# A change to a kernel

A Trainium2 kernel in raw Bass. Each change is traced through the code before it is run; then its result is given, and at the end why.

## The inputs

From the reference program:

~~~python
D_MODEL = 2048
BATCH = 1
SEQ = 256
DEPTH = 1
N_MEM = 256
MEM_HEADS = 4
MEM_HD = 256
BRANCH_WIDTH = 1024
MEM_WIDTH = MEM_HEADS * MEM_HD
HG_HEADS = 8
HG_DK = 128
HG_DV = 128
HG_WIDTH = HG_HEADS * HG_DK
HG_CHUNK = 64
MLA_HEADS = 8
MLA_Q_RANK = 512
MLA_KV_RANK = 512
MLA_NOPE = 128
MLA_ROPE = 64
MLA_V = 128
MLA_QK = MLA_NOPE + MLA_ROPE
MLA_WIDTH = MLA_HEADS * MLA_V
ROPE_THETA = 10000.0
Q_BLOCK = 128
N_BRANCH = 3
D_FF = -(-8 * D_MODEL // (3 * 256)) * 256
ALPHA = (2.0 * DEPTH) ** 0.25
BETA = (8.0 * DEPTH) ** -0.25
LN_EPS = 1e-5
RMS_EPS = 1e-6
IN_SPLITS = (HG_WIDTH, HG_WIDTH, HG_WIDTH, HG_WIDTH, HG_WIDTH,
             MLA_Q_RANK, MLA_KV_RANK, MLA_ROPE, MEM_WIDTH, N_BRANCH * D_MODEL)
IN_WIDTH = sum(IN_SPLITS)
kernel_name = "hybrid_hgrn2_mla_memory_deepnorm_encoder"
_drawn_inputs = setup_inputs
def setup_inputs(seed: int = 0) -> dict:
    key = jax.random.key(seed)
    ks = jax.random.split(key, 24)
    f32 = jnp.float32
    L = DEPTH
    def nrm(k, shape, scale):
        return jax.random.normal(k, shape, f32) * scale
    def gain(k, shape):
        return 1.0 + 0.02 * jax.random.normal(k, shape, f32)
    return {
        "x": nrm(ks[0], (BATCH, SEQ, D_MODEL), 1.0),
        "mem": nrm(ks[1], (BATCH, N_MEM, D_MODEL), 1.0),
        "positions": jnp.tile(jnp.arange(SEQ, dtype=jnp.int32)[None, :], (BATCH, 1)),
        "ln_emb_g": gain(ks[2], (D_MODEL,)),
        "ln_emb_b": nrm(ks[3], (D_MODEL,), 0.02),
        "hgrn_lb_logits": nrm(ks[4], (2, DEPTH + 1, HG_WIDTH), 0.5),
        "w_in": nrm(ks[5], (L, D_MODEL, IN_WIDTH), D_MODEL ** -0.5),
        "hgrn_norm_g": gain(ks[6], (L, HG_DV)),
        "mla_g_cq": gain(ks[7], (L, MLA_Q_RANK)),
        "mla_g_ckv": gain(ks[8], (L, MLA_KV_RANK)),
        "mla_w_uq": nrm(ks[9], (L, MLA_Q_RANK, MLA_HEADS * MLA_QK), MLA_Q_RANK ** -0.5),
        "mla_w_ukv": nrm(ks[10], (L, MLA_KV_RANK, MLA_HEADS * (MLA_NOPE + MLA_V)), MLA_KV_RANK ** -0.5),
        "mem_w_kv": nrm(ks[11], (L, D_MODEL, 2 * MEM_WIDTH), D_MODEL ** -0.5),
        "w_branch": nrm(ks[12], (L, N_BRANCH, BRANCH_WIDTH, D_MODEL), BETA * BRANCH_WIDTH ** -0.5),
        "w_o": nrm(ks[13], (L, D_MODEL, D_MODEL), BETA * D_MODEL ** -0.5),
        "ln1_g": gain(ks[14], (L, D_MODEL)),
        "ln1_b": nrm(ks[15], (L, D_MODEL), 0.02),
        "w_ffn_gate": nrm(ks[16], (L, D_MODEL, D_FF), D_MODEL ** -0.5),
        "w_ffn_up": nrm(ks[17], (L, D_MODEL, D_FF), D_MODEL ** -0.5),
        "w_ffn_down": nrm(ks[18], (L, D_FF, D_MODEL), BETA * D_FF ** -0.5),
        "ln2_g": gain(ks[19], (L, D_MODEL)),
        "ln2_b": nrm(ks[20], (L, D_MODEL), 0.02),
    }
def setup_inputs(seed=0):
    import zlib
    import numpy as np
    out = dict(_drawn_inputs(seed))
    spreads = {}
    factors = {'mem': 3.369,
     'ln_emb_b': 2.709,
     'hgrn_lb_logits': 8.0,
     'hgrn_norm_g': 177.424,
     'mla_g_cq': 8.0,
     'mla_g_ckv': 8.0,
     'mla_w_uq': 3.732,
     'mla_w_ukv': 3.011,
     'mem_w_kv': 3.171,
     'ln1_g': 2.673,
     'ln2_g': 24.731,
     'ln2_b': 24.382,
     'ln1_b': 6.073}
    for name, (base, spread) in spreads.items():
        noise = np.random.default_rng([zlib.crc32(name.encode()), seed]).standard_normal(out[name].shape)
        drawn = base * np.exp(spread * noise) if base else spread * noise
        out[name] = __import__('jax').numpy.asarray(drawn.astype(out[name].dtype))
    for name, factor in factors.items():
        out[name] = (out[name] * factor).astype(out[name].dtype)
    return out
~~~

## The kernel

This version passes the check below. Parts that the changes do not touch are left out, as marked.

~~~python
from contextlib import ExitStack
import numpy as np
import concourse.bass as bass
from concourse import mybir
F32 = mybir.dt.float32
F32R = mybir.dt.float32r
I32 = mybir.dt.int32
ALU = mybir.AluOpType
ACT = mybir.ActivationFunctionType
P = 128
D = 2048
T = 256
TT = T // P
KD = D // P
BW = 1024
NB = BW // P
RANK = 512
KR = RANK // P
HEADS = 8
NOPE, ROPE, VD = 128, 64, 128
HALF = ROPE // 2
# ... lines 22 to 26 left out
SQ = 32
QUADS = P // SQ
# ... lines 29 to 40 left out
FIRST = {}
PIECES = 0
for _name, _count in PHASES:
    FIRST[_name] = PIECES
# ... lines 45 to 59 left out
U_KM, U_VM, U_GATES = 0, 4, 8
# ... lines 61 to 77 left out
HALF_PIECE = PIECE // 2
# ... lines 79 to 81 left out
MEM_PARTS = [slice(4 * c, 4 * c + 4) for c in range(4)]
EXTRA = 4
W_O_ORDER = [(0, 0), (0, 1), (1, 0), (1, 1), (0, 2), (0, 3), (1, 2), (1, 3)] + [(c, q) for c in (2, 3) for q in range(4)]
UNITS = U_GATES + 24
STATS_SLOT, NORM_SLOT = 6, 8
CONST_SLOT = 16
FOUR_BLOCKS = [FIRST["uq_nope"], FIRST["uq_nope"] + 1, FIRST["uq_rope"], FIRST["uk"], FIRST["uk"] + 1]
LN_SLOT = 11
HG_SLOT, HG_STEPS, PAIRS = FIRST["i_hg"] + 1, 12, 4
# ... lines 91 to 97 stand in the diff
        self.c, self.i, self.step = c, i, step
    def __add__(self, k):
        return Nth(self.c + k, self.i, self.step)
    def at(self, m):
        assert self.step % m == 0
        return self.c % m
    def over(self, m):
        assert self.step % m == 0
        return self.c // m if self.i is None else self.i * (self.step // m) + self.c // m
    def value(self):
        return self.over(1)
def hg_count(pair, step):
    return 11 * pair + (step if step < 10 else 10)
def encoder_program(nc, stream, mem_t, x, pos, ln_rows, lb_logits, hg_gain, c_gains, inv_freq, identity, level_masks,
                    head_mask, out):
    scratch = nc.dram_tensor("scratch", (UNITS, P, 512), F32, kind="Internal").ap()
# ... lines 114 to 120 left out
    def at(name, kb, shape, dt=F32):
        return nc.alloc_sbuf_tensor_at(name, [P] + shape, dt, offset=base + int(kb * KB))
# ... lines 123 to 136 left out
    prob_t = at("prob_t", 100.5, [2, T])
# ... lines 138 to 154 left out
    hg_rs = at("hg_rs", 154, [2, T])
    tot_fw = at("tot_fw", 156, [2, T])
    tot_bw = at("tot_bw", 158, [2, T])
# ... lines 158 to 167 stand in the diff
    c_tok = at("c_tok", 180, [2, TT, RANK])
    k_rope = at("k_rope", 180, [2, T])
    v_mla = at("v_mla", 188, [TT, BW])
    c_hi = at("c_hi", 196, [2 * KR, T], F32R)
    c_lo = at("c_lo", 204, [2 * KR, T], F32R)
    ym_hi = at("ym_hi", 196, [NB, T], F32R)
    ym_lo = at("ym_lo", 204, [NB, T], F32R)
    yc_hi = at("yc_hi", 160, [NB, T], F32R)
    yc_lo = at("yc_lo", 168, [NB, T], F32R)
# ... lines 177 to 183 left out
    c_sq = at("c_sq", 136, [RANK])
    rope_x = at("rope_x", 212, [4, T])
    rope_swapped = at("rope_swapped", 216, [4, T])
# ... lines 187 to 192 stand in the diff
    h_tok = at("h_tok", 104, [TT, D])
    ln0_rows = at("ln0_rows", 120, [2, D])
    c_blocks = at("c_blocks", 148, [2, TT * QUADS, P])
# ... lines 196 to 236 left out
    with ExitStack() as ctx:
        pair = [ctx.enter_context(nc.psum_tensor(f"pair{i}", [P, 2, 512], F32)) for i in range(2)]
        side = [ctx.enter_context(nc.psum_tensor(f"side{i}", [P, 512], F32)) for i in range(4)]
        def sem(name):
            return ctx.enter_context(nc.semaphore(name))
# ... lines 242 to 282 left out
        c_scaled = sem("c_scaled")
        rows_blocked = sem("rows_blocked")
        rows_out = sem("rows_out")
# ... lines 286 to 297 stand in the diff
        hg_mult = sem("hg_mult")
        hg_taken = sem("hg_taken")
        hg_square_h = sem("hg_square_h")
# ... lines 301 to 303 left out
        hg_gated = sem("hg_gated")
        yh_h = sem("yh_h")
        yh_l = sem("yh_l")
# ... lines 307 to 314 stand in the diff
        p_blocked = sem("p_blocked")
        p_out = sem("p_out")
        p_in = sem("p_in")
        pt_done = sem("pt_done")
        valued = sem("valued")
        y_h = sem("y_h")
        y_l = sem("y_l")
# ... lines 322 to 366 left out
        def slices(land):
            return land.rearrange("p (s k j) -> p k s j", k=4, j=SQ)
        def squared(tokens):
            return tokens.rearrange("p k (s j) -> p k s j", j=SQ)
# ... lines 371 to 414 left out
            return pair[GROUP["ffn"] % 2][:, t, :]
        def plain_pair():
# ... lines 417 to 422 stand in the diff
        def hg_at(n, later):
            k = n - later - HG_SLOT
            return divmod(k, HG_STEPS) if 0 <= k < HG_STEPS * PAIRS else None
        @block.sync
        def _(sp):
# ... lines 428 to 451 left out
            def load(n):
                if n.c >= 4 and not extra(n) and not ahead(n):
                    after_extra = n.i is None and 0 <= n.c - FIRST["ffn"] < EXTRA
                    sp.wait_ge(piece_used, (n + (-3 - EXTRA if after_extra else -3)).value())
                part = columns_of_two(n)
                if part is None:
                    j = n.c - FIRST["w_o"]
                    c = FIRST["w_o"] + 4 * W_O_ORDER[j][0] + W_O_ORDER[j][1] if 0 <= j < 16 else n.c
                    src, dst = stream[c] if n.i is None else stream[bass.ds(n.value(), 1)]\
                        .rearrange("o p c -> p (o c)"), raw_of(n)
                else:
                    src, dst = part, raw_of(n).rearrange("p (h c) -> p h c", h=2)
                sp.dma_start(dst, src).then_inc(landed(n)[0], 16)
            def carry_prob(n):
                u = unit_at(n, 6)
                if u is not None:
                    sp.wait_ge(p_blocked, u + 1)
                    sp.dma_start(prob_scratch[u].rearrange("t p e -> p t e"),
                                 prob_blocks[:].rearrange("p (t e) -> p t e", t=TT)).then_inc(p_out, 16)
                u = unit_at(n, 7)
                if u is not None:
# ... lines 473 to 478 stand in the diff
                            .then_inc(p_in, 16)
            def loads(a, b):
                rounds = (b - a) // 4
                if rounds > 1 and b <= FIRST["c_q"]:
                    with sp.Fori(0, rounds) as i:
                        for j in range(4):
                            load(Nth(a + j, i, 4))
                    a += 4 * rounds
                for n in range(a, b):
                    load(Nth(n))
                    carry_prob(n)
            def gain_and_bias(dst, row, r, done):
                sp.dma_start(dst[:, r, :], ln_rows[row + r:row + r + 1, :].to_broadcast([P, D])).then_inc(done, 16)
# ... lines 492 to 516 left out
            def fetch(u, land, done):
                for m in range(QUADS):
                    src = of_square(turned_scratch[u], m)
                    sp.dma_start(land[SQ * m:SQ * m + SQ].rearrange("p (s e) -> p s e", e=P), src).then_inc(done, 16)
# ... lines 521 to 539 left out
            for n in range(20, HG_END + 1):
# ... lines 541 to 546 left out
                if n in TURNED_SAVED:
                    save_rows(TURNED_SAVED.index(n))
                if n in TURNED_FETCHED[:F_ROWS]:
                    fetch_f(TURNED_FETCHED.index(n))
            sp.wait_ge(hg_mult, hg_count(PAIRS - 1, 9) + 1)
            sp.wait_ge(rows_out, 16 * (2 + len(TURNED)))
            for c in range(2):
                fetch(2 + TURNED.index(("g_hg", c)), g_land[:, c], qg_back)
            loads(HG_END + 1, HG_END + 6)
            sp.wait_ge(hg_normed, PAIRS)
# ... lines 557 to 570 stand in the diff
                sp.wait_ge(m_blocked, c + 1)
                sp.dma_start(merged_scratch[c].rearrange("t p e -> p t e"), by_tile(merged_blocks[:])).then_inc(m_out, 16)
            def fetch_merged(c):
# ... lines 574 to 576 left out
                for m in range(QUADS):
                    src = of_square(merged_scratch[c], m)
                    dst = merged_land[SQ * m:SQ * m + SQ, c % 2].rearrange("p (s e) -> p s e", e=P)
                    sp.dma_start(dst, src).then_inc(m_in, 16)
            for k in range(12):
                load(Nth(first + 2 * k))
                load(Nth(first + 2 * k + 1))
                if k == 0:
                    sp.wait_ge(valued, UNITS_ATTN)
# ... lines 586 to 588 left out
                if k >= 3:
                    wait_taken(sp, GROUP["branch"] + k - 3)
                unit = U_GATES + 2 * k
# ... lines 592 to 603 left out
            def fetch_z(c):
                part = slice(c * 512, (c + 1) * 512)
# ... lines 606 to 650 left out
            def fetch_ff(c):
# ... lines 652 to 655 left out
                for m in range(QUADS):
                    src = of_square(ff_scratch[c], m)
                    dst = ff_land[i][SQ * m:SQ * m + SQ].rearrange("p (s e) -> p s e", e=P)
                    sp.dma_start(dst, src).then_inc(ff_in[i], 16)
# ... lines 660 to 752 left out
        def _(pool):
            pool.memset(ones[:], 1.0).then_inc(ones_set, 1)
            def hg_pack_k(p, s):
# ... lines 756 to 761 left out
                if s == 11:
                    pool.wait_ge(hg_taken, hg_count(p, 9) + 1)
                    o = q_hg[:, 2 * p:2 * p + 2, :]
                    pool.tensor_tensor(dst, o, o, ALU.mult).then_inc(hg_packed_k, 1)
# ... lines 766 to 769 left out
                if s == 0:
                    pool.tensor_tensor(dst, pre_c[:], pre_d[:], ALU.add).then_inc(hg_packed_k, 1)
# ... lines 772 to 777 left out
                last.then_inc(hg_packed_k, 1)
# ... lines 779 to 791 left out
        def _(act):
# ... lines 793 to 797 left out
            def split_hi(n):
# ... lines 799 to 801 left out
                act.activation(hi_of(n), raw_of(n), ACT.Copy).then_inc(extra_h if extra(n) else h_ready, 1)
            def ended(n):
                act.wait_ge(piece_used, n.value() if isinstance(n, Nth) else n)
            def spill_group(n, g, unit, token_major=False):
                ended(n)
                for j in range(2 if token_major else 1):
# ... lines 808 to 822 left out
                    act.dma_start(scratch[w], spill[:, w % 4, :]).then_inc(spilled[w % 4], 16)
            def take(n, g, dst, func, columns=T, half=None):
# ... lines 825 to 828 left out
                act.activation(dst, pair[g % 2][:, :, 0:columns], func).then_inc(pair_free[g % 2], 1)
            for e, (n, c) in enumerate(EARLY_PARTS):
                if e < len(MEM_PARTS):
                    k = MEM_PARTS[e]
                    act.wait_ge(mem_in[min(e, 2)], 16)
                    act.activation(mem_hi[:, k, :], mem_raw[:, k, :], ACT.Copy).then_inc(mem_h, 1)
# ... lines 835 to 837 left out
                act.activation(weight_hi[:, n, c:c + HALF_PIECE], raw[:, n, c:c + HALF_PIECE], ACT.Copy).then_inc(early_h, 1)
# ... lines 839 to 848 left out
            def turned_part(b, k0):
                act.wait_ge(turned, k0 + b + 1)
                t, k = b // 4, 4 * (b % 4)
                act.activation(act_hi[:, k:k + 4, t * P:(t + 1) * P],
                               turn_bank(b).rearrange("p (k t) -> p k t", k=4), ACT.Copy).then_inc(turned_h, 1)
            def load_table(func):
                act.activation(spare, hgain, func)
            def low_half(n, g, blocks=2):
# ... lines 857 to 859 left out
                act.activation(low_a[:, g % 2, 0:blocks], pair[g % 2][:, 0:blocks, T:2 * T], ACT.Copy).then_inc(low_made, 1)
# ... lines 861 to 865 left out
            def slot(n):
# ... lines 867 to 880 left out
                if n == CONST_SLOT + 2:
                    act.wait_ge(ones_set, 1)
                    act.activation(ones_hi[:], ones[:], ACT.Copy).then_inc(ones_set, 1)
# ... lines 884 to 891 left out
                if 2 <= j <= 8 and j % 2 == 0:
                    w = U_KM + j // 2 - 1
                    wait_taken(act, GROUP["mem_k"] + j // 2 - 1)
                    act.dma_start(scratch[w], spill[:, w % 4, :]).then_inc(spilled[w % 4], 16)
                j = n - FIRST["mem_v"]
                if j in (4, 8):
                    spill_group(n, GROUP["mem_v"] + j // 4 - 1, U_VM + 2 * (j // 4 - 1), True)
# ... lines 899 to 903 left out
                if n in TURNED_TAKEN:
                    i = TURNED_TAKEN.index(n)
                    name, c = TURNED[i]
                    rows = f_rows if i < F_ROWS else qg_rows
# ... lines 908 to 914 stand in the diff
                    f, c = (f_fw, f_bw)[i // 2], i % 2
                    if i == 0:
                        act.wait_ge(h_saved, 32)
                    act.wait_ge(f_in, 16 * QUADS * (i + 1))
                    act.activation(squared(f[:, 4 * c:4 * c + 4, :]), slices(f_land[:, i % 2]), ACT.Sigmoid)\
# ... lines 920 to 928 left out
                for j in range(2):
# ... lines 930 to 944 left out
                    if n == first + 14:
                        act.wait_ge(c_in, 16 * QUADS * (j + 1))
                        act.wait_ge(const_in, 16 * 8)
                        for k in range(KR):
                            act.activation(c_hi[:, KR * j + k, :].rearrange("p (s j) -> p s j", j=SQ),
                                           slices(c_land[:, j])[:, k],
                                           ACT.Copy, scale=cgain[:, KR * j + k:KR * j + k + 1]).then_inc(c_hi_done, 1)
                if n == FIRST["uq_rope"] + 1:
                    for w in range(4):
                        act.wait_ge(spilled[w], 16 * 2)
                    for b in range(2):
                        take(n, GROUP["uq_rope"] + b, rope_x[:, 2 * b:2 * b + 2, :], ACT.Copy,
                             half=FOUR_BLOCKS.index(n - 1) + 1 if b == 0 else None)
                        wait_taken(act, GROUP["uq_rope"] + b)
                    swap_halves(4)
                j = n - FIRST["uv"]
# ... lines 961 to 967 stand in the diff
                    wait_taken(act, g)
                    swap_halves(1)
                probabilities(n)
                now = hg_at(n, 0)
                if now and now[1] <= 8:
# ... lines 973 to 977 left out
                    if s == 0:
                        last = act.activation(q_hat[:, k % 2], q_hg[:, 2 * p:2 * p + 2, :], ACT.Copy)
                    else:
                        w = 1 << (s - 1)
                        for hand, src in ((0, pre_b), (1, pre_a)):
                            last = act.activation(
                                q_hat[:, k % 2].rearrange("p h (b e c) -> p (h b) e c", e=2, c=w)[:, :, hand, :],
                                src[:].rearrange("p h (b e c) -> p (h b) e c", e=2, c=w)[:, :, hand, :], ACT.Copy)
                    last.then_inc(hg_packed_q, 1)
                now = hg_at(n, 1)
                if now and now[1] == 11:
# ... lines 989 to 991 left out
                    act.activation(square_hi[:, k % 2], k_hat[:, k % 2], ACT.Copy).then_inc(hg_square_h, 1)
# ... lines 993 to 998 left out
                if n == HG_END + 2:
                    act.wait_ge(qg_back, 16 * QUADS * 2)
                    act.activation(g_land[:], g_land[:], ACT.Sigmoid).then_inc(g_open, 1)
                if n == HG_END + 4:
                    act.wait_ge(hg_gated, 1)
                    act.activation(yh_hi[:], q_hg[:], ACT.Copy).then_inc(yh_h, 1)
                if n == HG_END + 8:
# ... lines 1006 to 1013 stand in the diff
                    act.wait_ge(maxed, u + 1)
                    if u >= 1:
                        act.wait_ge(p_blocked, u)
                    scale = MLA_SCALE if u < HEADS else MEM_SCALE
                    for t in range(TT):
                        last = act.activation(prob[:, t, :], side[2][:, t * T:(t + 1) * T], ACT.Exp,
                                              bias=row_max[:, t:t + 1], scale=scale,
                                              accum_out=row_sum[:, t:t + 1])
                    last.then_inc(exped, 1)
            def probabilities(n):
                u = unit_at(n, 6)
                if u is not None:
# ... lines 1026 to 1035 stand in the diff
                        act.activation(ym_hi[:, u, :], side[3][:, 0:T], ACT.Copy).then_inc(y_h, 1)
                    else:
                        b = 2 * (u - HEADS)
                        act.activation(yc_hi[:, b:b + 2, :], side[3][:].rearrange("p (k t) -> p k t", k=2), ACT.Copy)\
                           .then_inc(y_h, 1)
            for n in range(1, FIRST["branch"]):
                slot(n)
            n = FIRST["branch"]
# ... lines 1044 to 1085 left out
            def part_split(p, j):
# ... lines 1087 to 1090 left out
                act.activation(part_hi[:, k % 3, :], part_of(WEIGHT[j]), ACT.Copy).then_inc(part_h, 1)
            def plain_split(p, j):
                m = PLAIN * p + j
                act.wait_ge(plain_in[plain_slot(m)], 16 * (m // 3 + 1))
                act.activation(weight_hi[:, plain_slot(m), :], raw[:, plain_slot(m), :], ACT.Copy).then_inc(plain_h, 1)
# ... lines 1096 to 1100 left out
            def copy_first(p):
# ... lines 1102 to 1104 left out
                act.activation(sums[:, 0, :], side[0][:], ACT.Copy).then_inc(first_copied, 1)
            def round_form(f):
# ... lines 1107 to 1109 left out
                act.activation(form_hi[:, f], form_raw[:, f], ACT.Copy).then_inc(form_h, 1)
# ... lines 1111 to 1166 left out
        def _(dve):
# ... lines 1168 to 1246 left out
            def rotate(dst, blocks, k):
                dve.wait_ge(swapped, 64 * (k + 1))
                c, s = (a[:].rearrange("p (o t) -> p o t", o=1).to_broadcast([P, blocks, T]) for a in (cos, sin))
                x, other = rope_x[:, 0:blocks, :], rope_swapped[:, 0:blocks, :]
                dve.tensor_tensor(x, x, c, ALU.mult)
                dve.tensor_tensor(other, other, s, ALU.mult).then_inc(rope_turned, 1)
                dve.wait_ge(rope_turned, k + 1)
                return dve.scalar_tensor_tensor(out=dst, in0=other, scalar=rope_sign, in1=x, op0=ALU.mult, op1=ALU.add)
            def hg_make(p, s):
# ... lines 1256 to 1284 left out
                for a, hand, tot, f in ((pre_a, 1, tot_fw, f_fw), (pre_b, 0, tot_bw, f_bw),
                                        (pre_c, 0, tot_fw, f_fw), (pre_d, 1, tot_bw, f_bw)):
                    by = totals(tot, f)[:, :, 1 - hand:2 - hand].to_broadcast([P, 2 * n, w])
                    last = dve.tensor_tensor(blocks(a, hand), blocks(a, hand), by, ALU.mult)
                if s < 8:
                    at_ = 2 * T - 4 * T // (2 * w)
                    for tot, f in ((tot_fw, f_fw), (tot_bw, f_bw)):
                        pairs = totals(tot, f)
                        flat = tot[:].rearrange("p h t -> p (h t)")
                        last = dve.tensor_tensor(flat[:, at_:at_ + 2 * n], pairs[:, :, 0], pairs[:, :, 1], ALU.mult)
                last.then_inc(hg_made, 1)
# ... lines 1296 to 1324 left out
            def attention(n):
# ... lines 1326 to 1333 left out
                u = unit_at(n, 2)
                if u is not None:
                    dve.wait_ge(exped, u + 1)
                    chain(dve.reciprocal(row_sum, row_sum))
                    for t in range(TT):
                        last = dve.tensor_scalar(prob[:, t, :], prob[:, t, :], row_sum[:, t:t + 1], None, ALU.mult)
                    chain(last)
                    if u:
                        dve.wait_ge(p_out, 16 * u)
                    for t in range(TT):
                        dst = prob_blocks[:].rearrange("p (t m k b) -> p t k m b", m=QUADS, t=TT, k=2)[:, t]
# ... lines 1345 to 1351 stand in the diff
                        dve.tensor_tensor(ym_lo[:, u, :], side[3][:, 0:T], ym_hi[:, u, :].bitcast(F32), ALU.subtract)\
                           .then_inc(y_l, 1)
                    else:
                        b = 2 * (u - HEADS)
                        dve.tensor_tensor(yc_lo[:, b:b + 2, :], side[3][:].rearrange("p (k t) -> p k t", k=2),
                                          yc_hi[:, b:b + 2, :].bitcast(F32), ALU.subtract).then_inc(y_l, 1)
            def add_halves(n, g, dst, blocks=2):
                dve.wait_ge(low_made, LOW[g] + 1)
                dve.tensor_tensor(dst, pair[g % 2][:, 0:blocks, 0:T], low_a[:, g % 2, 0:blocks], ALU.add)\
# ... lines 1361 to 1369 left out
            def slot(n):
# ... lines 1371 to 1391 left out
                if n in (STATS_SLOT, STATS_SLOT + 1):
                    t = n - STATS_SLOT
                    dve.wait_ge(x_in[t], 16)
                    for c in range(4):
                        last = part_stats(t, c, h_tok)
# ... lines 1397 to 1421 left out
                if n - 7 in TURNED_TAKEN[:F_ROWS]:
# ... lines 1423 to 1426 left out
                    for h in range(4 * c, 4 * c + 4):
                        last = dve.tensor_scalar(f[:, h, :], f[:, h, :], lb_rest[:, d, h:h + 1], lb[:, d, h:h + 1],
                                                 ALU.mult, ALU.add)
                    last.then_inc(f_done, 1)
                for j in range(2):
# ... lines 1432 to 1443 left out
                    if n == first + 15:
                        for k in range(KR):
                            b = KR * j + k
                            dve.wait_ge(c_hi_done, b + 1)
                            last = dve.scalar_tensor_tensor(out=c_lo[:, b, :].rearrange("p (s j) -> p s j", j=SQ),
                                                            in0=slices(c_land[:, j])[:, k],
                                                            scalar=cgain[:, b:b + 1],
                                                            in1=c_hi[:, b, :].bitcast(F32)
                                                            .rearrange("p (s j) -> p s j", j=SQ),
                                                            op0=ALU.mult, op1=ALU.subtract)
                        last.then_inc(c_lo_done, 1)
                if n == FIRST["uq_rope"] + 2:
# ... lines 1456 to 1469 stand in the diff
                    for c in range(2):
                        heads = squared(q_hg[:, 4 * c:4 * c + 4, :])
                        last = dve.tensor_tensor(heads, heads, slices(g_land[:, c]), ALU.mult)
                    last.then_inc(hg_gated, 1)
# ... lines 1474 to 1479 stand in the diff
            n = FIRST["branch"]
            split_lo(Nth(n + LOOK))
            g0 = GROUP["branch"]
# ... lines 1483 to 1488 left out
            def lo_of_merged(c):
                dve.wait_ge(merged_h, c + 1)
                part = (slice(None), slice(4 * c, 4 * c + 4))
# ... lines 1492 to 1494 left out
            for k in range(12):
# ... lines 1496 to 1508 left out
                dst = acc if b == 0 else product[:]
                dve.tensor_tensor(dst, pair[group % 2][:], gate[:, k % 3], ALU.mult).then_inc(pair_free[group % 2], 1)
# ... lines 1511 to 1518 left out
            def residual(g, c):
# ... lines 1520 to 1523 left out
                for t in range(TT):
                    last = part_stats(t, c, z)
# ... lines 1526 to 1578 left out
            def lo_of_ff(c):
                i = c if c < 2 else 2 + (c - 2) % 3
                dve.wait_ge(ff_h, c + 1)
                dve.tensor_tensor(squared(ff_both[:, c, 1]), slices(ff_land[i][:]),
                                  squared(ff_both[:, c, 0].bitcast(F32)), ALU.subtract).then_inc(ff_l, 1)
# ... lines 1584 to 1589 left out
            def part_split(p, j):
                dve.wait_ge(part_h, PRODUCTS * p + j + 1)
                w = WEIGHT[j]
                dve.tensor_tensor(part_lo_of(w), part_of(w), part_hi[:, (PRODUCTS * p + j) % 3, :].bitcast(F32),
                                  ALU.subtract).then_inc(part_l, 1)
            def plain_split(p, j):
                m = PLAIN * p + j
                dve.wait_ge(plain_h, m + 1)
                dve.tensor_tensor(weight_lo[:, plain_slot(m), :], raw[:, plain_slot(m), :],
                                  weight_hi[:, plain_slot(m), :].bitcast(F32), ALU.subtract).then_inc(plain_l, 1)
# ... lines 1600 to 1618 left out
            def take_sums(p):
# ... lines 1620 to 1624 left out
                dve.tensor_tensor(x1, x3, side[2][:], ALU.add).then_inc(bank_read, 1)
# ... lines 1626 to 1764 left out
        def _(pe):
# ... lines 1766 to 1774 left out
            def early_piece(n):
# ... lines 1776 to 1803 left out
                mm.then_inc(piece_used, 1)
# ... lines 1805 to 1842 left out
            def f_piece(n, g, half, both):
# ... lines 1844 to 1848 left out
                mm.then_inc(piece_used, 1)
            def t_piece(n, g, quarter, quarters, hi, lo, between=None):
# ... lines 1851 to 1860 left out
                mm.then_inc(piece_used, 1)
            def tile_by_tile(n, g, count, quarters, hi, lo, between=None):
                for t in range(TT):
                    for q in range(quarters - count, quarters):
                        m = n - quarters + q
                        by_group = hi is None
                        mm = tokens(Nth(m), g, 0 if by_group else 4 * q, ff_both[:, q, 0] if by_group else hi,
                                    ff_both[:, q, 1] if by_group else lo, q == 0, q == quarters - 1, (t,))
                        if t == 1:
                            mm.then_inc(piece_used, 1)
                            if between:
                                between(q)
                    if t == 0:
                        mm.then_inc(tile_summed, 1)
            def four_blocks(n, g, hi, lo, k0):
                begin(n)
                for b in range(4):
                    if b % 2 == 0:
                        begin_group(g + b // 2)
                    mm = features_by_three(n, pair[(g + b // 2) % 2][:, b % 2, 0:T], 512, b * P, 4, k0, hi, lo, True, True)
                    if b == 1:
                        mm.then_inc(two_blocks, 1)
                mm.then_inc(piece_used, 1)
            def turn(b, src, k0, rows):
# ... lines 1885 to 1890 left out
                for j in range(4):
                    mm = pe.transpose(turn_bank(b)[:, j * P:(j + 1) * P], src[:, t, (k + j) * P:(k + j + 1) * P],
                                      ident[:])
                mm.then_inc(turned, 1)
            def hg_multiply(p, s):
# ... lines 1896 to 1904 left out
                if s < 8:
                    tile, across = HG_SQUARE[s]
                    for h in range(2):
                        for c in range(0, T, tile):
                            r, q = c % P, c ^ across
                            o = h * T + q
                            mm = pe.matmul(bank[r:r + tile, o:o + tile], k_hat[:, k % 2, h, c:c + tile],
                                           q_hat[:, k % 2, h, q:q + tile], start=True, stop=True,
                                           tile_position=(0, r))
                elif s == 8:
                    for h in range(2):
                        for m in range(TT):
                            mm = pe.matmul(bank[:, (2 * h + m) * P:(2 * h + m + 1) * P],
                                           k_hat[:, k % 2, h, (1 - m) * P:(2 - m) * P],
                                           q_hat[:, k % 2, h, m * P:(m + 1) * P], start=True, stop=True)
                elif s == 9:
                    pe.wait_ge(hg_taken, k)
                    for h in range(2):
                        for m in range(TT):
                            o = bank[:, (2 * h + m) * P:(2 * h + m + 1) * P]
                            v = slice((2 * p + h) * VD, (2 * p + h + 1) * VD)
                            pe.matmul(o, v_hg[:, m, v], att[:, h, m, :], start=True, stop=False)
                            mm = pe.matmul(o, v_hg[:, 1 - m, v], att_x[:, h, m, :], start=False, stop=True)
                else:
                    pe.wait_ge(hg_square_l, p + 1)
                    for part in (square_hi, square_lo):
                        mm = pe.matmul(bank[:], ones_hi[:], part[:, k % 2].rearrange("p h t -> p (h t)"),
# ... lines 1932 to 1940 stand in the diff
                        for k in range(2):
                            mm = pe.matmul(side[3][:, 0:T], v_mla[:, k, u * VD:(u + 1) * VD], prob_t[:, k, :],
                                           start=k == 0, stop=k == 1)
                    else:
# ... lines 1945 to 1964 stand in the diff
                            pe.matmul(out, q_nope[:, u, tok], k_nope[:, u, :], start=True, stop=False)
                            mm = pe.matmul(out, q_rope[:, u // 2, tok], k_rope[:, u % 2, :], start=False, stop=True)
# ... lines 1967 to 1973 stand in the diff
                    for b in (2 * (n - LN_SLOT), 2 * (n - LN_SLOT) + 1):
                        turn(b, h_tok, 0, h_done)
# ... lines 1976 to 2023 left out
                .then_inc(piece_used, 1)
            after(n.c)
# ... lines 2026 to 2034 stand in the diff
            n, g = FIRST["w_o"], GROUP["w_o"]
            for j, (c, q) in enumerate(W_O_ORDER[:12]):
# ... lines 2037 to 2046 left out
            for t in range(TT):
                for q in range(4):
                    pe.wait_ge(turned_l, 8 + 4 * t + q + 1)
                    mm = tokens(Nth(n + q), g % 2, 4 * q, act_hi, act_lo, q == 0, q == 3, (t,))
                    if t == 1:
                        mm.then_inc(piece_used, 1)
# ... lines 2053 to 2056 left out
            def product(p, j, out, hi, lo):
# ... lines 2058 to 2062 left out
                for k in range(4):
# ... lines 2064 to 2066 left out
                    mm = pe.matmul(out, lo[:, a, :], w_hi[:, k], start=False, stop=j >= 6 and j != 11 and k == 3)
                mm.then_inc(part_used, 1)
            def plain(p, j):
# ... lines 2070 to 2078 left out
                for t in range(TT):
                    out, tok = plain_pair()[:, t, :].rearrange("p (h c) -> p h c", h=2), slice(t * P, (t + 1) * P)
                    for k in range(4):
# ... lines 2082 to 2084 left out
                        mm = pe.matmul(out, act_lo[:, a, tok], w_hi[:, k], start=False, stop=q == 3 and k == 3)
                mm.then_inc(plain_used, 1)
# ... lines 2087 to 2162 left out
    at, begin = 0, {}
# ... lines 2164 to 2168 left out
        part = w[k0 * P:(k0 + kts) * P]
        part = part[:, columns]
# ... lines 2171 to 2194 left out
    for part in (0, NOPE):
# ... lines 2196 to 2248 left out
~~~

## The check

Each version is built for the chip and then run in the instruction-level simulator with its race detector on. The run must end, and the outputs must be finite and agree with the reference within bounds. A version can fail by a data race, a semaphore race, a deadlock, NaN or inf, wrong values, a read of memory that it has not written, or a refusal by the build. The simulator fills memory that was never written with NaN and refuses most reads of bytes that still belong to an earlier tile.

## Change 1, to the kernel above

~~~diff
--- before.py
+++ after.py
@@ -91,7 +91,7 @@
 HG_SQUARE = [(32, 0)] * 6 + [(32, 32), (64, 64)]
 HG_END = HG_SLOT + HG_STEPS * PAIRS + 3
 ATTN_SLOTS = [FIRST["q_mem"] + 4 + 4 * u for u in range(HEADS)] + [HG_END + 10 + 3 * u for u in range(MEM_HEADS)]
-assert ATTN_SLOTS[-1] + 7 < FIRST["branch"]
+assert ATTN_SLOTS[-1] + 8 < FIRST["branch"]
 UNITS_ATTN = len(ATTN_SLOTS)
 class Nth:
     def __init__(self, c, i=None, step=0):
@@ -158,10 +158,15 @@
     yh_hi = at("yh_hi", 104, [NB, T], F32R)
     yh_lo = at("yh_lo", 112, [NB, T], F32R)
     g_land = at("g_land", 128, [2, 4 * T])
-    q_mem = at("q_mem", 120, [NB, T])
+    qm_hi = at("qm_hi", 120, [NB, T], F32R)
+    qm_lo = at("qm_lo", 144, [NB, T], F32R)
     qm_land = at("qm_land", 152, [2, 4 * T])
     k_mem = at("k_mem", 128, [NB, T])
     v_mem = at("v_mem", 136, [2, TT, 512])
+    km_lo = at("km_lo", 128, [NB, T], F32R)
+    vm_lo = at("vm_lo", 136, [2, TT, 512], F32R)
+    vm_hi = at("vm_hi", 152, [2, TT, 512], F32R)
+    km_hi = at("km_hi", 188, [NB, T], F32R)
     q_nope = at("q_nope", 160, [HEADS, T])
     q_rope = at("q_rope", 168, [4, T])
     k_nope = at("k_nope", 172, [HEADS, T])
@@ -187,6 +192,8 @@
     prob = at("prob", 220, [2, T])
     prob_blocks = at("prob_blocks", 182, [2 * T])
     prob_land = at("prob_land", 184, [2 * T])
+    p_hi = at("p_hi", 100.5, [2, T], F32R)
+    p_lo = at("p_lo", 186, [2, T], F32R)
     mem_raw = at("mem_raw", 164, [KD, T])
     mem_both = at("mem_both", 180, [KD, 2, T], F32R)
     mem_hi, mem_lo = mem_both[:, :, 0, :], mem_both[:, :, 1, :]
@@ -286,12 +293,10 @@
         c_in = sem("c_in")
         c_hi_done = sem("c_hi_done")
         c_lo_done = sem("c_lo_done")
-        q_rotated = sem("q_rotated")
+        rotated = sem("rotated")
         two_blocks = sem("two_blocks")
         swapped = sem("swapped")
         rope_turned = sem("rope_turned")
-        k_rotated = sem("k_rotated")
-        kz_done = sem("kz_done")
         hg_made = sem("hg_made")
         hg_packed_q = sem("hg_packed_q")
         hg_packed_k = sem("hg_packed_k")
@@ -307,8 +312,11 @@
         qg_back = sem("qg_back")
         g_open = sem("g_open")
         gates_open = sem("gates_open")
-        qm_ready = sem("qm_ready")
-        mem_back = sem("mem_back")
+        mem_split_h = sem("mem_split_h")
+        mem_split_l = sem("mem_split_l")
+        k_back = sem("k_back")
+        v_back = sem("v_back")
+        p_lo_done = sem("p_lo_done")
         scored = sem("scored")
         maxed = sem("maxed")
         exped = sem("exped")
@@ -417,6 +425,12 @@
             return pair[(GROUP["ffn"] + 1) % 2]
         def unit_at(n, later):
             return ATTN_SLOTS.index(n - later) if n - later in ATTN_SLOTS else None
+        def valued_at(n, later):
+            u = unit_at(n, later + 6)
+            if u is not None and u < HEADS:
+                return u
+            u = unit_at(n, later + 7)
+            return u if u is not None and u >= HEADS else None
         def wait_taken(eng, g):
             g = g if isinstance(g, Nth) else Nth(g)
             eng.wait_ge(pair_free[g.at(2)], g.over(2) + 1)
@@ -473,6 +487,8 @@
                     sp.wait_ge(p_out, 16 * (u + 1))
                     if u:
                         sp.wait_ge(pt_done, u)
+                    if u > HEADS:
+                        sp.wait_ge(p_lo_done, u - HEADS)
                     for m in range(QUADS):
                         src = of_square(prob_scratch[u], m)
                         sp.dma_start(prob_land[SQ * m:SQ * m + SQ].rearrange("p (s e) -> p s e", e=2 * SQ), src)\
@@ -557,14 +573,14 @@
             sp.wait_ge(qg_back, 16 * QUADS * 2)
             for c in range(2):
                 fetch(2 + TURNED.index(("q_mem", c)), qm_land[:, c], qg_back)
-            loads(HG_END + 6, HG_END + 10)
+            loads(HG_END + 6, HG_END + 9)
             sp.wait_ge(yh_l, 1)
-            for k, (unit, dst) in enumerate(((U_KM, k_mem[:].rearrange("p (u b) t -> p u (b t)", b=2)),
-                                             (U_VM, v_mem[:].rearrange("p j t c -> p (j t) c")))):
-                sp.dma_start(dst, scratch[unit:unit + 4].rearrange("u p c -> p u c")).then_inc(mem_back, 16)
-                load(Nth(HG_END + 10 + k))
-                carry_prob(HG_END + 10 + k)
-            loads(HG_END + 12, HG_END + 13)
+            for k, (unit, dst, back) in enumerate(((U_KM, k_mem[:].rearrange("p (u b) t -> p u (b t)", b=2), k_back),
+                                                   (U_VM, v_mem[:].rearrange("p j t c -> p (j t) c"), v_back))):
+                sp.dma_start(dst, scratch[unit:unit + 4].rearrange("u p c -> p u c")).then_inc(back, 16)
+                load(Nth(HG_END + 9 + k))
+                carry_prob(HG_END + 9 + k)
+            loads(HG_END + 11, HG_END + 13)
             first = FIRST["branch"]
             loads(HG_END + 13, first)
             def save_merged(c):
@@ -908,7 +924,7 @@
                     if i:
                         act.wait_ge(rows_blocked, 2 + i)
                     if i == F_ROWS:
-                        act.wait_ge(kz_done, 1)
+                        act.wait_ge(rotated, 3)
                     take(n, GROUP[name] + c, rows[:], ACT.Copy, 512)
                 if n - 6 in TURNED_TAKEN[:F_ROWS]:
                     i = TURNED_TAKEN.index(n - 6)
@@ -961,7 +977,7 @@
                 if 1 <= j <= 2:
                     take(n, GROUP["uv"] + j - 1, v_mla[:, :, (j - 1) * 512:j * 512], ACT.Copy, 512)
                 if n == FIRST["k_rope"] + 1:
-                    act.wait_ge(q_rotated, 1)
+                    act.wait_ge(rotated, 1)
                     ended(n)
                     g = GROUP["k_rope"]
                     act.activation(rope_x[:, 0, :], pair[g % 2][:, 0, 0:T], ACT.Copy).then_inc(pair_free[g % 2], 1)
@@ -1006,8 +1022,15 @@
                     act.wait_ge(qg_back, 16 * QUADS * 4)
                     act.wait_ge(yh_l, 1)
                     for c in range(2):
-                        act.activation(squared(q_mem[:, 4 * c:4 * c + 4, :]), slices(qm_land[:, c]), ACT.Copy)\
-                           .then_inc(qm_ready, 1)
+                        act.activation(squared(qm_hi[:, 4 * c:4 * c + 4, :]), slices(qm_land[:, c]), ACT.Copy)\
+                           .then_inc(mem_split_h, 1)
+                if n == HG_END + 9:
+                    act.wait_ge(k_back, 16)
+                    act.activation(km_hi[:], k_mem[:], ACT.Copy).then_inc(mem_split_h, 1)
+                if n == HG_END + 10:
+                    act.wait_ge(v_back, 16)
+                    act.wait_ge(mem_split_l, 2)
+                    act.activation(vm_hi[:], v_mem[:], ACT.Copy).then_inc(mem_split_h, 1)
             def attention(n):
                 u = unit_at(n, 1)
                 if u is not None:
@@ -1026,10 +1049,11 @@
                     act.wait_ge(p_in, 16 * QUADS * (u + 1))
                     if u >= 1:
                         act.wait_ge(valued, u)
-                    act.activation(squared(prob_t[:]), prob_land[:].rearrange("p (s k j) -> p k s j", k=2, j=SQ), ACT.Copy)\
+                    to = prob_t if u < HEADS else p_hi
+                    act.activation(squared(to[:]), prob_land[:].rearrange("p (s k j) -> p k s j", k=2, j=SQ), ACT.Copy)\
                        .then_inc(pt_done, 1)
             def normed_values(n):
-                u = unit_at(n, 7)
+                u = valued_at(n, 1)
                 if u is not None:
                     act.wait_ge(valued, u + 1)
                     if u < HEADS:
@@ -1345,7 +1369,7 @@
                         last = dve.transpose(dst, prob[:, t, :].rearrange("p (k m b) -> p k m b", k=2, m=QUADS))
                     last.then_inc(p_blocked, 1)
             def attention_lo(n):
-                u = unit_at(n, 7)
+                u = valued_at(n, 1)
                 if u is not None:
                     dve.wait_ge(y_h, u + 1)
                     if u < HEADS:
@@ -1456,14 +1480,14 @@
                     for b in range(2):
                         wait_taken(dve, GROUP["uq_rope"] + b)
                     dve.wait_ge(trig, 2)
-                    rotate(q_rope[:], 4, 0).then_inc(q_rotated, 1)
+                    rotate(q_rope[:], 4, 0).then_inc(rotated, 1)
                 if n == FIRST["k_rope"] + 2:
                     wait_taken(dve, GROUP["k_rope"])
-                    rotate(rope_x[:, 1:2, :], 1, 1).then_inc(k_rotated, 1)
-                    dve.wait_ge(k_rotated, 1)
+                    rotate(rope_x[:, 1:2, :], 1, 1).then_inc(rotated, 1)
+                    dve.wait_ge(rotated, 2)
                     for h in range(2):
                         last = dve.tensor_scalar(k_rope[:, h, :], rope_x[:, 1, :], head_rows[:, h:h + 1], None, ALU.mult)
-                    last.then_inc(kz_done, 1)
+                    last.then_inc(rotated, 1)
                 if n == HG_END + 3:
                     dve.wait_ge(g_open, 1)
                     dve.wait_ge(hg_normed, 4)
@@ -1474,6 +1498,25 @@
                 if n == HG_END + 5:
                     dve.wait_ge(yh_h, 1)
                     dve.tensor_tensor(yh_lo[:], q_hg[:], yh_hi[:].bitcast(F32), ALU.subtract).then_inc(yh_l, 1)
+                if n == HG_END + 8:
+                    for c in range(2):
+                        dve.wait_ge(mem_split_h, c + 1)
+                        part = (slice(None), slice(4 * c, 4 * c + 4))
+                        dve.tensor_tensor(squared(qm_lo[part]), slices(qm_land[:, c]), squared(qm_hi[part].bitcast(F32)),
+                                          ALU.subtract).then_inc(mem_split_l, 1)
+                if n == HG_END + 9:
+                    dve.wait_ge(mem_split_h, 3)
+                    dve.tensor_tensor(km_lo[:], k_mem[:], km_hi[:].bitcast(F32), ALU.subtract).then_inc(mem_split_l, 1)
+                if n == HG_END + 10:
+                    dve.wait_ge(mem_split_h, 4)
+                    dve.tensor_tensor(vm_lo[:], v_mem[:], vm_hi[:].bitcast(F32), ALU.subtract).then_inc(mem_split_l, 1)
+                u = valued_at(n, 0)
+                if u is not None and u >= HEADS:
+                    dve.wait_ge(pt_done, u + 1)
+                    if u > HEADS:
+                        dve.wait_ge(valued, u)
+                    dve.tensor_tensor(squared(p_lo[:]), prob_land[:].rearrange("p (s k j) -> p k s j", k=2, j=SQ),
+                                      squared(p_hi[:].bitcast(F32)), ALU.subtract).then_inc(p_lo_done, 1)
                 attention_lo(n)
             for n in range(1, FIRST["branch"]):
                 slot(n)
@@ -1932,9 +1975,13 @@
                                        start=part is square_hi, stop=part is square_lo)
                 mm.then_inc(hg_mult, 1)
             def attention(n):
-                u = unit_at(n, 6)
+                u = valued_at(n, 0)
                 if u is not None:
-                    pe.wait_ge(pt_done, u + 1)
+                    if u < HEADS:
+                        pe.wait_ge(pt_done, u + 1)
+                    else:
+                        pe.wait_ge(mem_split_l, 4)
+                        pe.wait_ge(p_lo_done, u - HEADS + 1)
                     if u >= 1:
                         pe.wait_ge(y_l, u)
                     if u < HEADS:
@@ -1945,20 +1992,20 @@
                         for b in range(2):
                             f = (2 * (u - HEADS) + b) * P
                             for k in range(2):
-                                mm = pe.matmul(side[3][:, b * T:(b + 1) * T],
-                                               v_mem[:, f // 512, k, f % 512:f % 512 + P], prob_t[:, k, :],
-                                               start=k == 0, stop=k == 1)
+                                v = (slice(None), f // 512, k, slice(f % 512, f % 512 + P))
+                                for j, (w, a) in enumerate(((vm_hi, p_hi), (vm_hi, p_lo), (vm_lo, p_hi))):
+                                    mm = pe.matmul(side[3][:, b * T:(b + 1) * T], w[v], a[:, k, :],
+                                                   start=k == 0 and j == 0, stop=k == 1 and j == 2)
                     mm.then_inc(valued, 1)
                 u = unit_at(n, 0)
                 if u is not None:
                     if u == 0:
-                        pe.wait_ge(kz_done, 1)
+                        pe.wait_ge(rotated, 3)
                         pe.wait_ge(c_lo_done, 2)
                     else:
                         pe.wait_ge(exped, u)
                     if u == HEADS:
-                        pe.wait_ge(mem_back, 32)
-                        pe.wait_ge(qm_ready, 2)
+                        pe.wait_ge(mem_split_l, 3)
                     for t in range(TT):
                         out, tok = side[2][:, t * T:(t + 1) * T], slice(t * P, (t + 1) * P)
                         if u < HEADS:
@@ -1967,7 +2014,9 @@
                         else:
                             for j in range(2):
                                 b = 2 * (u - HEADS) + j
-                                mm = pe.matmul(out, q_mem[:, b, tok], k_mem[:, b, :], start=j == 0, stop=j == 1)
+                                for i, (w, a) in enumerate(((qm_hi, km_hi), (qm_hi, km_lo), (qm_lo, km_hi))):
+                                    mm = pe.matmul(out, w[:, b, tok], a[:, b, :], start=j == 0 and i == 0,
+                                                   stop=j == 1 and i == 2)
                     mm.then_inc(scored, 1)
             def after(n):
                 if LN_SLOT <= n < LN_SLOT + 4:
@@ -2026,9 +2075,13 @@
             t_phase("q_mem", 8, 4, act_hi, act_lo)
             t_phase("g_hg", 8, 4, act_hi, act_lo)
             t_phase("gates", 48, 4, act_hi, act_lo)
-            pe.wait_ge(yh_l, 1)
-            pe.wait_ge(y_l, UNITS_ATTN)
             for k in range(12):
+                if k == 0:
+                    pe.wait_ge(yh_l, 1)
+                if k == 1:
+                    pe.wait_ge(y_l, HEADS)
+                if k == 2:
+                    pe.wait_ge(y_l, UNITS_ATTN)
                 hi, lo = ((yh_hi, yh_lo), (ym_hi, ym_lo), (yc_hi, yc_lo))[k % 3]
                 for q in range(2):
                     t_piece(Nth(FIRST["branch"] + 2 * k + q), GROUP["branch"] + k, q, 2, hi, lo)
~~~

### Trace

1. Hunks in order.
- `ATTN_SLOTS[-1] + 8`: a slot assert.
- `q_mem` becomes `qm_hi` (120) and `qm_lo` (144). New: `km_lo` (128), `vm_lo` (136), `vm_hi` (152), `km_hi` (188), each 8 KiB. New 2 KiB: `p_hi` (100.5), `p_lo` (186).
- Semaphores: five leave; `rotated`, `mem_split_h`, `mem_split_l`, `k_back`, `v_back`, `p_lo_done` enter.
- `valued_at`: memory units use slot +7 instead of +6.
- sync: `p_lo_done` wait; `k_mem`/`v_mem` DMAs one load earlier, one semaphore each.
- scalar: high halves; `p_hi` for units 8 to 11; y halves follow `valued_at`.
- vector: low halves, `p_lo`, `rotated`.
- tensor: three-product scores and values; branch waits spread over k=0, 1, 2.

2. Does the slot assert hold? `hg_count` and `HG_STEPS` give HG_END = FIRST["i_hg"]+1+48+3 = FIRST["i_hg"]+52. The last unit is at HG_END+19, so the new assert needs HG_END+27 < FIRST["branch"]. From q_mem the printed phases run 8, 8 and 48 pieces, so branch = q_mem+64 if those are all. With i_hg sixteen pieces before q_mem, HG_END = q_mem+36 and 63 < 64 holds. `PHASES` is left out, so only consistency is shown.

3. Is the single `rotated` ambiguous? Vector increments it after q_rope (1), after the rotated key (2) and after the second `k_rope` write (3), all on one engine in program order. The Trainium skill's TensorE page calls VectorE's queue strict FIFO. Scalar waits 1 before reusing `rope_x`, vector waits 2 before reading its key, scalar and tensor wait 3. Each value means one increment.

4. Does `km_hi` at 188..196 destroy `v_mla` (188..196)? Unit 7 scores at q_mem+32, its values come at +38, and scalar's `normed_values` waits `valued` >= 8 at q_mem+39. `km_hi` is written at HG_END+9 = q_mem+45 under step 2's layout. Scalar has therefore already waited for the last `v_mla` read.

5. `qm_hi` and `qm_lo`. Scalar writes `qm_hi` at HG_END+8 after `qg_back` 256 and `yh_l`. Vector subtracts from `qm_land` after `mem_split_h` 1 and 2. What else lives at 144..152? `c_blocks` (148..156) is early. Some HGRN buffers are in omitted lines; vector has waited `hg_normed` 4 at HG_END+3 and itself finished reading `q_hg` at +5. Could `spill`, still used by the gates, be there? Scalar waits all four `spilled` before writing `rope_x` (212), and `rope_x` with `rope_swapped` covers exactly 8 KiB, which points to `spill` at 212. No printed live buffer overlaps.

6. `k_mem` to `km_lo` is in place. SP raises `k_back` 16; scalar waits 16, writes `km_hi`, and raises `mem_split_h` to 3; vector waits 3 and writes each element over itself. Scalar's read is over by then. Operand shapes match element for element, and a two-tensor op has no two-port mode, so the overlap caution for single-source copies does not apply.

7. `v_mem` likewise: `vm_hi` at 152 covers `qm_land`, whose last readers are vector's two `qm_lo` ops; scalar waits `mem_split_l` >= 2 first. Vector then waits `mem_split_h` 4. The counts are 1, 2 (q), 3 (k), 4 (v) on both semaphores, each raised by one engine. Separate `k_back` and `v_back` mean a full 16 is one DMA's landing, as the Trainium skill's DMA page demands of transfers in flight together.

8. Can SP's earlier position deadlock? It now loads through HG_END+8, then waits `yh_l`, which vector makes in slot HG_END+5. If vector first splits piece +5+LOOK, LOOK up to 3 is covered. LOOK's value is left out; `load` waits `n-3` counts, so at most four raw pieces are in flight. The chain g_open (+2), hg_gated (+3), yh_h (+4), yh_l (+5) needs nothing from load +9. The sequence 6..8, 9, 10, 11..12, 13.. repeats and drops no load.

9. Scores for unit 8, HG_END+10. Tensor waits `mem_split_l` 3: both q low halves and `km_lo`; the high halves precede those. Six matmuls per t: start only at j=0,i=0, stop at j=1,i=2. The second t opens its own columns of `side[2]` after the first group has ended, so clearing bits loses nothing. All operands are F32R, written by scalar or vector under F32R names, 128 stationary columns by 256 moving.

10. Probabilities, unit 8 (n0 = HG_END+10). Scalar at n0+6 waits `p_in` and `valued` 8, so the last `prob_t` read is done before `p_hi` lands on the same bytes. Vector at n0+7 waits `pt_done` 9 and writes `p_lo`. Tensor at n0+7 waits `mem_split_l` 4 and `p_lo_done` 1. Unit 9: scalar waits `valued` 9, which followed `p_lo_done` 1, so vector's `p_hi` read is over; vector waits `valued` 9 before rewriting `p_lo`. Unit 11 needs `valued` 11 and `p_lo_done` 4. No access is loose.

11. `prob_land` now has two readers. SP for u=9 waits `pt_done` 9 and `p_lo_done` 1; u=11 waits `pt_done` 11 and `p_lo_done` 3. For u=8 the predecessor had no vector reader, so `if u > HEADS` is right. Could that wait cycle? It is made after load n0+7 of the later unit, while `p_lo` of the former is in that unit's n0+4; with the lookahead bound of step 8 the weights needed are loaded.

12. `p_lo` at 186..188 sits between `prob_land` (184..186) and `v_mla` (188); `c_tok` there is long consumed before scores, since `c_lo_done` gates unit 0.

13. Values: per b, k=0,j=0 starts and k=1,j=2 stops in `side[3]`; b=1 starts after b=0 ended. Tensor waits `y_l` >= u, and vector's `attention_lo` follows scalar's `y_h`, so no two engines meet in that bank. Unit 8's y halves run at n0+8, before unit 9's values at n0+10.

14. Branch waits: k=0 uses yh after `yh_l`; k=1 uses ym after `y_l` 8; k=2 uses yc after 12. Starting k=0 early writes only `pair`, taken through `pair_free`. Scratch gate loads still wait `valued` UNITS_ATTN. Unit 11's `y_l` is at HG_END+27, before branch, so vector reaches it.

15. Legality. `squared` and `slices` give three free dims, already used by passing vector ops; `vm_lo`'s [2,2,512] has three as well. Semaphores net +1; the merging of rotation semaphores hints at a tight count, and many declarations are left out, so no total can be formed.

16. Forecast. No fault follows from the printed lines. The riskiest new access is `km_hi` over `v_mla`, closed by scalar's `act.wait_ge(valued, u + 1)` for unit 7; next is `p_hi` over `prob_t`, closed by `act.wait_ge(valued, u)`. Remaining doubt is omitted layout at 144, the semaphore total and the phase order. A pass is expected.

Verdict before the run: it passes the check (chance of passing: 80 in 100).

### Result

The version passed the check. It also gave the right result on a Trainium2 chip.

## Why change 1 passed

A near version failed with a data race:

~~~text
PsumBankConflict: PSUM bank conflict (core 0): PE WRITE(side3) and the earlier Activation READ(side3) both use PSUM bank 7, partitions 0-31, and nothing orders them: the earlier instruction is Activation instruction #219 and engine PE is only synchronized with Activation instructions through #216.
Prior Instruction I-1750 : ACT Activation wait:S[valued]>=1 out=[dt.float32r@ym_hi_103_set:[[2048, 128], [1, 256]]] in=[dt.float32@side3_set:[[512, 128], [1, 256]], 0, 1, 0] func=ActivationFunctionType.Copy  update:S[y_h]++1
[cut]
~~~

From that version to this one:

~~~diff
--- before.py
+++ after.py
@@ -427,6 +427,9 @@
             return ATTN_SLOTS.index(n - later) if n - later in ATTN_SLOTS else None
         def valued_at(n, later):
-            first = n - later - (6 if n - later - 6 in ATTN_SLOTS[:HEADS] else 7)
-            return ATTN_SLOTS.index(first) if first in ATTN_SLOTS else None
+            u = unit_at(n, later + 6)
+            if u is not None and u < HEADS:
+                return u
+            u = unit_at(n, later + 7)
+            return u if u is not None and u >= HEADS else None
         def wait_taken(eng, g):
             g = g if isinstance(g, Nth) else Nth(g)
~~~

The easiest place to break is `valued_at`, which now decides for tensor, scalar and vector when a unit's values are handled. Head units (below `HEADS`) belong at slot +6 and memory units at +7, each exactly once. The guards `u < HEADS` and `u >= HEADS` ensure it.

The near version took `first = n - later - (6 if ... else 7)` and returned any unit found at `first`. At a head unit's slot +7 the test for 6 fails, 7 is subtracted, and the same head is returned again. For unit 0, tensor would then repeat its values into `side[3]`: `pt_done` >= 1 is already met, and `if u >= 1` skips the `y_l` wait.

The message fits: PE writes side3 while the Activation read with `wait:S[valued]>=1`, output `ym_hi`, is unordered with it. The printed part does not name the PE instruction. The read it names waits `valued` >= 1 and writes `ym_hi`, so it is unit 0's, and the write that no wait holds behind it is a matmul of unit 0's second visit.

The rule comes from the message, and the Trainium skill's PSUM page agrees: two engines on one bank and quadrant need ordering. With one visit per unit, `pe.wait_ge(y_l, u)` orders each write after the previous unit's readers, because vector raises `y_l` only after `y_h`.

The chip run covers the passing version; no chip run of the near version is shown.

The trace in hindsight. The forecast was right. Step 13 decided most: it closes `side[3]` with `y_l` >= u. It assumed one visit per unit; no step tested `valued_at` for returning a head twice, which is the near version's fault, so the real risk was only half closed. No step's conclusion is false, but step 2 credits `hg_count`, which plays no part in `HG_END`: `HG_SLOT`, `HG_STEPS` and `PAIRS` give it. Recounted: HG_END is `FIRST["i_hg"]` + 52, the last unit HG_END+19, its `y_l` HG_END+27; five semaphores leave and six enter, net +1; unit 11's fetch waits `pt_done` 11 and `p_lo_done` 3. Steps 2, 4 and 14 rest on an assumed phase layout, step 5 on a guessed place for `spill`, steps 8 and 11 on an unseen `LOOK`. The run settles the assert, the semaphore total and the absence of a deadlock or a reported overlap at 144.

To carry over. When a change moves some units of a software pipeline to a later slot through a shared selector, evaluate the selector at both offsets for both kinds of unit and check that each unit is returned exactly once, since waits skipped for the first unit do not protect a second visit.
